# A change to a kernel

A Trainium2 kernel in raw Bass. Each change is traced through the code before it is run; then its result is given, and at the end why.

## The inputs

From the reference program:

~~~python
D_MODEL = 1024
BATCH = 1
SEQ = 256
DEPTH = 1
MIX_WIDTH = D_MODEL
N_MLSTM_HEADS = 4
MLSTM_HEAD_DIM = 128
MLSTM_WIDTH = N_MLSTM_HEADS * MLSTM_HEAD_DIM
N_SB_HEADS = 8
SB_HEAD_DIM = 64
SB_WIDTH = N_SB_HEADS * SB_HEAD_DIM
CONV_WIDTH = 4
MLSTM_CHUNK = 128
SB_BLOCK = 128
PROJ_WIDTH = 4 * MLSTM_WIDTH + 2 * N_MLSTM_HEADS + 3 * SB_WIDTH
PROJ_SPLITS = (2 * MLSTM_WIDTH, 3 * MLSTM_WIDTH, 4 * MLSTM_WIDTH,
               4 * MLSTM_WIDTH + N_MLSTM_HEADS, 4 * MLSTM_WIDTH + 2 * N_MLSTM_HEADS)
MEM_TOKENS = 256
N_XATTN_HEADS = 4
XATTN_HEAD_DIM = D_MODEL // N_XATTN_HEADS
PEER_HEADS = 8
PEER_N_KEYS = 128
PEER_N_EXPERTS = PEER_N_KEYS * PEER_N_KEYS
PEER_TOPK = 16
PEER_QUERY_DIM = 256
PEER_HALF = PEER_QUERY_DIM // 2
PEER_CHUNK = 128
EPS = 1e-6
DEPTH_2 = 2
N_META = 16
D_CONV = 512
CONV_A_WIDTH = 3
DN_HEADS = 4
DN_HEAD_DIM = 128
DN_DIM = DN_HEADS * DN_HEAD_DIM
DN_CONV_WIDTH = 4
DN_CHUNK = 64
D_MIX = D_CONV + DN_DIM
SWA_HEADS = 16
SWA_KV_HEADS = 4
def setup_inputs(seed=0):
    out = dict(first_inputs(seed))
    for name, value in second_inputs(seed + 1).items():
        if name != "x":
            out[name + "_2"] = value
    return out
def setup_inputs(seed=0):
    import zlib
    import numpy as np
    out = dict(_drawn_inputs(seed))
    spreads = {}
    factors = {'conv_b': 2.932,
     'igate_b': 64.0,
     'mlstm_norm_g': 3.519,
     'sb_norm_g': 3.438,
     'xattn_norm_g': 8.0,
     'mem_norm_g': 8.0,
     'ffn_norm_g': 7.608,
     'dn_norm_w_2': 3.315,
     'swa_q_norm_w_2': 8.0,
     'swa_k_norm_w_2': 8.0,
     'swa_sinks_2': 8.0}
    for name, (base, spread) in spreads.items():
        noise = np.random.default_rng([zlib.crc32(name.encode()), seed]).standard_normal(out[name].shape)
        drawn = base * np.exp(spread * noise) if base else spread * noise
        out[name] = __import__('jax').numpy.asarray(drawn.astype(out[name].dtype))
    for name, factor in factors.items():
        out[name] = (out[name] * factor).astype(out[name].dtype)
    return out
~~~

## The kernel

This version passes the check below. Parts that the changes do not touch are left out, as marked.

~~~python
from contextlib import ExitStack
import numpy as np
import concourse.bass as bass
from concourse import mybir
F32 = mybir.dt.float32
F32R = mybir.dt.float32r
U32 = mybir.dt.uint32
ALU = mybir.AluOpType
ACT = mybir.ActivationFunctionType
AX = mybir.AxisListType
P = 128
T1 = 256
# ... lines 13 to 20 left out
CHUNKS = [(0, 16), (16, 128), (144, 128)]
HEAD = 385
LEVELS = [1, 2, 4, 8, 16, 32, 64]
# ... lines 24 to 32 left out
    at, out = 0, {}
# ... lines 34 to 71 left out
    def up(self, *key):
        assert self.marks.get(key, (self.sem,))[0] is self.sem
        self.n += 1
        self.marks[key] = (self.sem, self.n)
        self.ends[self.name] = (self.sem, self.n)
        return self.sem, 1
    def at(self, *key):
        return self.marks[key] if self.final else self.marks.get(key, (self.sem, 0))
    def now(self):
        return self.sem, self.n
    def end(self, name):
        return self.ends.get(name, (self.sem, 0)) if self.final else (self.sem, 0)
    def wait_ge(self, sem, value):
        if value and self.passed.get(sem.name, 0) < value:
            self.passed[sem.name] = value
            self.e.wait_ge(sem, value)
# ... lines 88 to 204 left out
def build(nc, d):
    top = ExitStack()
    with top:
# ... lines 208 to 211 left out
        T = Lane({s: sem(f"tensor_{s}") for s in STAGES})
        V = Lane({s: sem(f"vector_{s}") for s in STAGES})
        A = Lane({s: sem(f"scalar_{s}") for s in STAGES})
        G = Lane({s: sem(f"gpsimd_{s}") for s in STAGES})
        S = Lane({})
# ... lines 217 to 302 left out
        with ExitStack() as ph:
# ... lines 304 to 316 left out
            AT, QKD, Qm, XX, Yb = ([sbuf(ph, f"{name}{ci}", [ln] + dims + [ln if sq else P])
                                    for ci, (_, ln) in enumerate(CHUNKS)]
                                   for name, dims, sq in (("AT", [4], True), ("QKD", [4], True),
                                                          ("Qm", [2, 4], True), ("XX", [2, 4], True),
                                                          ("Yb", [4], True)))
        Kd = [bbt[0:16, :, 0:P], AT[1][:, :, :]]
        Vb = [bbt[0:16, :, P:2 * P], Yb[1][:, :, :], Yb[2][:, :, :]]
# ... lines 324 to 353 left out
        def C(name, lo=0, hi=None):
# ... lines 355 to 365 left out
        def mm(out, pairs, start=True, stop=True):
            for k, pr in enumerate(pairs):
                ins = T.e.matmul(pr[2] if len(pr) > 2 else out, pr[0], pr[1], start=(start and k == 0),
                                 stop=(stop and k == len(pairs) - 1), skip_group_check=True)
            return ins
        def tr(out, in_, n):
            return T.e.transpose(out, in_, ident[0:n, 0:n])
        def copyA(out, in_):
            return A.e.activation(out, in_, ACT.Copy, bias=0.0, scale=1.0)
# ... lines 375 to 411 left out
        def split_scalar(n):
# ... lines 413 to 415 left out
            copyA(high(n), slab(n)).then_inc(*A.up("whi", n))
# ... lines 417 to 420 left out
        def split_half_scalar(i):
            hs = slice(1024 * i, 1024 * i + 1024)
            A.wait_ge(*loaded(0))
            copyA(high(0)[:, hs], slab(0)[:, hs]).then_inc(*A.up("whi", 0, i))
# ... lines 425 to 625 left out
        def mlstm_tensor(h, s):
            ea, ex, b0, b1 = lstm_bufs(h)
            if s == 0:
# ... lines 629 to 636 left out
                mm(b0[:, :], [(bsel(h), mrow.rearrange("p a t -> p (a t)"))]).then_inc(*T.up("mb", h))
# ... lines 638 to 646 left out
            elif s == 7:
# ... lines 648 to 652 left out
                mm(None, [(vtok[:, 0, hc], ea[:, 0:T1], b0[:, 0:T1]), (vtok[:, 1, hc], ea[:, T1:384], b0[:, P:T1])])
                mm(None, [(C("ones"), ea[:, 0:T1], b0[:, T1:512]), (C("ones"), ea[:, T1:384], b0[:, T1 + P:512])]).then_inc(*T.up("lN", h))
# ... lines 655 to 657 left out
        def mlstm_vector(h, s):
            ea, ex, b0, b1 = lstm_bufs(h)
            e0 = ex[:, 0:T1]
            if s == 2:
# ... lines 662 to 664 left out
                stt(ea[:, 0:T1], b0[:, 0:T1], ccol[:, 0, h:h + 1], NMI[:, 0:T1], ALU.add, ALU.add).then_inc(*V.up("t0", h))
            elif s == 3:
                stt(ea[:, T1:384], b0[:, P:T1], ccol[:, 1, h:h + 1], NMI[:, T1:384], ALU.add, ALU.add).then_inc(*V.up("t1", h))
# ... lines 668 to 671 left out
            elif s == 8:
                V.wait_ge(*T.at("lN", h))
                V.wait_ge(*A.at("tx", h))
                V.e.tensor_tensor(e0, b0[:, T1:512], e0, ALU.max).then_inc(*V.up("m0", h))
            elif s == 9:
                V.wait_ge(*V.at("m0", h))
                stt(e0, b0[:, T1:512], -1.0, e0, ALU.mult, ALU.max).then_inc(*V.up("m1", h))
# ... lines 679 to 685 left out
            elif s == 12:
                V.wait_ge(*V.at("m3", h))
                V.e.tensor_tensor(e0, b0[:, 0:T1], e0, ALU.mult).then_inc(*V.up("num", h))
# ... lines 689 to 693 left out
        def mlstm_scalar(h, s):
            ea, ex, b0, b1 = lstm_bufs(h)
# ... lines 696 to 698 left out
            elif s == 5:
                A.wait_ge(*V.at("t1", h))
                act(ex[:, 0:T1], b0[:, T1:2 * T1], ACT.Exp).then_inc(*A.up("tx", h))
# ... lines 702 to 765 left out
        def stick_scalar(h, s):
# ... lines 767 to 776 left out
            elif s == 10:
                A.wait_ge(*T.at("sO", h))
                copyA(qs[lo:hi, p, :], b[lo:hi, 0:T1]).then_inc(*A.up("so", h))
# ... lines 780 to 1056 left out
        def unit_scalar(h, n, s):
# ... lines 1058 to 1062 left out
            elif s == 9:
# ... lines 1064 to 1066 left out
                copyA(O[n][0][:, 2 * h:2 * h + 2, :], b[:, 0:T1].rearrange("p (a t) -> p a t", a=2)).then_inc(*A.up("xh", h, n))
# ... lines 1068 to 1194 left out
        def xat_scalar_item(x):
            what = x[0]
            if what == "mixp":
# ... lines 1198 to 1200 left out
                copyA(MM[0][:, c, :], mixed[:, c, :]).then_inc(*A.up("mixhi", c))
# ... lines 1202 to 1225 left out
            elif what == "hh":
                _, n, half = x
                A.wait_ge(*T.at("ht", n, half))
                copyA(HP[0][:, 4 * half:4 * half + 4, n * P:n * P + P], B[(6, 2)[n] + half][:, :].rearrange("p (c t) -> p c t", c=4)).then_inc(*A.up("hh", n, half))
# ... lines 1230 to 1631 left out
        NL = [[i for i, q in enumerate(LEVELS) if q < ln] for _, ln in CHUNKS]
        CSTEPS = [9 + 4 * (len(x) - 1) for x in NL]
# ... lines 1634 to 1638 left out
        HALVES = (slice(0, 64), slice(64, P))
        CBANK = [(B[6], B[7]), (B[2], B[3]), (B[4], B[5])]
        RBANK = [(None, B[3], B[4], B[5]), (B[6], B[7], B[2], B[3]), (B[4], B[5], None, B[6])]
# ... lines 1642 to 1708 left out
        def part2_scalar(c):
            A.wait_ge(*T.at("pj", "w_in2", 13, 1))
            A.wait_ge(*V.at("mix2", c))
            copyA(HH[0][:, c, :], sqT[:, c, :]).then_inc(*A.up("m2hi", c))
# ... lines 1713 to 1778 left out
                V.wait_ge(*T.at("ob", k))
                o_ = kbt[:, k, :]
                stt(o_, o_, vcol("dn_g", 0), B[2 + k][:, 0:T2], ALU.mult, ALU.mult).then_inc(*V.up("on", k))
                V.wait_ge(*V.now())
                V.wait_ge(*A.at("z", k))
                V.e.tensor_tensor(sqT[:, 4 + k, :], o_, sqT[:, 4 + k, :], ALU.mult).then_inc(*V.up("mix2", 4 + k))
        def delta_scalar(what, h, s):
            if what == "unit":
                q = h
                if s == 0 and q == 1:
                    unit_squares(1)
                elif s == 2:
                    A.wait_ge(*T.at("usum", q))
                    A.wait_ge(*G.at("nrm_zero"))
                    act(nrm4[:, q, :], B[2 + 3 * q][0:4, 0:T2], ACT.Sqrt, bias=eps[0:4, :]).then_inc(*A.up("uroot", q))
            elif what == "bd" and s == 1:
                b = B[2 + h][:, 0:T2]
                A.wait_ge(*T.at("bd", h))
                A.wait_ge(*T.at("usum", 0))
                copyA(bbt[:, h, :], b).then_inc(*A.up("tb", h))
                act(ebT[:, h, :], b, ACT.Exp).then_inc(*A.up("tx2", h))
            elif what == "out" and s == 0:
                A.wait_ge(*A.at("o", 2))
                act(kbe[:, :, :], kbt[:, :, :], ACT.Square).then_inc(*A.up("osq"))
            elif what == "out" and s == 2:
                A.wait_ge(*T.at("osum"))
                act(nrm4[:, 0, :], B[7][0:4, 0:T2], ACT.Sqrt, bias=eps[0:4, :], scale=1.0 / 128).then_inc(*A.up("oroot"))
        def chunk_tensor(ci, s):
            (s0, ln), (b0, b1) = CHUNKS[ci], CBANK[ci]
            w = slice(s0, s0 + ln)
            Q4, X4, Y4 = Qm[ci], XX[ci], Yb[ci]
            X, XT = X4[:, 0, :, :], X4[:, 1, :, :]
            def at(b, h):
                return b[0:ln, h * ln:h * ln + ln]
            if s == 1:
                T.wait_ge(*V.at("tv", 3))
                T.wait_ge(*A.at("tx2", 3))
                for h in range(4):
                    ins = mm(at(b0, h), [(qkv[:, 4 + h, w], kbt[:, h, w])])
                ins.then_inc(*T.up("kk", ci))
            elif s == 2:
                for h in range(4):
                    ins = mm(at(b1, h), [(qkv[:, 4 + h, w], qkv[:, h, w])])
                ins.then_inc(*T.up("qk2", ci))
            elif s == 5:
                T.wait_ge(*V.at("XT", ci, 0))
                if ci:
                    for h in range(4):
                        for r in HALVES:
                            ins = mm(b0[r, 64 * h:64 * h + 64], [(XT[r, h, 0:64], ident[r, r])])
                else:
                    for h in range(4):
                        ins = tr(at(b0, h), XT[:, h, :], ln)
                ins.then_inc(*T.up("trX", ci))
            elif ci and 7 <= s < CSTEPS[ci] - 6:
                l, k = 1 + (s - 7) // 4, (s - 7) % 4
                if k == 0:
                    T.wait_ge(*(A.at("X", ci) if l == 1 else V.at("XT", ci, l - 1)))
                    T.wait_ge(*G.at("Q", ci, l))
                    for h in range(4):
                        for r in HALVES:
                            ins = mm(b1[r, 64 * h:64 * h + 64], [(Q4[r, l % 2, h, 0:64], X[r, h, 0:64])])
                    ins.then_inc(*T.up("QX", ci, l))
                elif k == 2:
                    T.wait_ge(*A.at("Y", ci, l))
                    for h in range(4):
                        for r in HALVES:
                            ins = mm(b0[r, 64 * h:64 * h + 64], [(Y4[r, h, 0:64], XT[r, h, 0:64])])
                    ins.then_inc(*T.up("YX", ci, l))
                    for h in range(4):
                        for r in HALVES:
                            ins = mm(b1[r, 64 * h:64 * h + 64], [(XT[r, h, 0:64], Y4[r, h, 0:64])])
                    ins.then_inc(*T.up("XY", ci, l))
            elif ci and CSTEPS[ci] - 6 <= s < CSTEPS[ci] - 2:
                up, lo, k = HALVES[0], HALVES[1], (s - 7) % 4
                if k == 0:
                    T.wait_ge(*V.at("XT", ci, 5))
                    for h in range(4):
                        ins = mm(b1[lo, 64 * h:64 * h + 64], [(AT[ci][up, h, 64:P], X[up, h, 0:64])])
                    ins.then_inc(*T.up("QX", ci, 6))
# ... lines 1859 to 1865 stand in the diff
                if k == 0:
                    T.wait_ge(*(A.at("X", ci) if l == 1 else V.at("XT", ci, l - 1)))
                    T.wait_ge(*G.at("Q", ci, l))
                    for h in range(4):
                        ins = mm(at(b1, h), [(Q4[:, l % 2, h, :], X[:, h, :])])
                    ins.then_inc(*T.up("QX", ci, l))
                elif k == 2:
                    T.wait_ge(*A.at("Y", ci, l))
                    for h in range(4):
                        ins = mm(at(b0, h), [(Y4[:, h, :], XT[:, h, :])])
                    ins.then_inc(*T.up("YX", ci, l))
                    if l + 1 in NL[ci]:
                        for h in range(4):
                            ins = mm(at(b1, h), [(XT[:, h, :], Y4[:, h, :])])
                        ins.then_inc(*T.up("XY", ci, l))
            elif s == CSTEPS[ci] - 2:
                T.wait_ge(*V.at("XT", ci, NL[ci][-1]))
                for h in range(4):
                    ins = tr(b0[0:ln, h * P:h * P + P], qkv[:, 8 + h, w], P)
                ins.then_inc(*T.up("trv", ci))
                if ci < 2:
                    for h in range(4):
                        ins = tr(b1[0:ln, h * P:h * P + P], qkv[:, 4 + h, w], P)
                    ins.then_inc(*T.up("trk", ci))
        def chunk_vector(ci, s):
            (s0, ln), (b0, b1) = CHUNKS[ci], CBANK[ci]
            w = slice(s0, s0 + ln)
            A4, D4, Q4, X4 = AT[ci], QKD[ci], Qm[ci], XX[ci]
            X, XT = X4[:, 0, :, :], X4[:, 1, :, :]
            if s == 0:
                for h in range(4):
                    V.wait_ge(*A.at("tb", h))
                    stt(A4[:, h, :], bbt[0:ln, h, w], cols[0:ln, ci, 0, h:h + 1], NMI[0:ln, 0:ln], ALU.subtract, ALU.add).then_inc(*V.up("dm", ci, h))
            elif s == 1 and ci < 2:
                V.e.tensor_tensor(el[0:ln, ci, 0, :], bbt[0:ln, :, s0 + ln - 1], cols[0:ln, ci, 0, :], ALU.subtract).then_inc(*V.up("el", ci))
            elif s == 3:
                V.wait_ge(*A.at("te2", ci))
                V.wait_ge(*T.at("qk2", ci))
                V.e.tensor_tensor(D4[:, :, :], heads(b1, ln), A4[:, :, :], ALU.mult).then_inc(*V.up("tqk", ci))
                if ci:
                    for i, r in enumerate(HALVES):
                        V.e.tensor_tensor(X[r, :, 64:P], heads(b0, ln)[r, :, r], A4[r, :, r], ALU.mult).then_inc(*V.up("td", ci, i))
                    up, lo = HALVES
                    V.wait_ge(*V.at("tqk", ci))
                    V.e.tensor_tensor(A4[up, :, lo], heads(b0, ln)[up, :, lo], A4[up, :, lo], ALU.mult).then_inc(*V.up("ta", ci))
                else:
                    V.wait_ge(*V.now())
                    V.e.tensor_tensor(A4[:, :, :], heads(b0, ln), A4[:, :, :], ALU.mult).then_inc(*V.up("ta", ci))
            elif s == 4 and ci:
                V.wait_ge(*V.at("ta", ci))
                V.e.tensor_tensor(Q4[:, 0, :, 0:64], X[:, :, 64:P], wide(LV[:, 0, :]), ALU.mult).then_inc(*V.up("Q0", ci))
                V.wait_ge(*V.now())
                V.e.tensor_tensor(XT[:, :, 0:64], wide(C("id64")), Q4[:, 0, :, 0:64], ALU.subtract).then_inc(*V.up("XT", ci, 0))
            elif s == 4:
                V.wait_ge(*V.at("ta", ci))
                V.e.tensor_tensor(Q4[:, 0, :, :], A4[:, :, :], wide(LV[0:ln, 0, 0:ln]), ALU.mult).then_inc(*V.up("Q0", ci))
                V.wait_ge(*V.now())
                V.e.tensor_tensor(XT, wide(ident[0:ln, 0:ln]), Q4[:, 0, :, :], ALU.subtract).then_inc(*V.up("XT", ci, 0))
            elif 7 <= s < CSTEPS[ci] - 2:
                l, k = 1 + (s - 7) // 4, (s - 7) % 4
                if k == 3 and ci and l == 6:
                    V.wait_ge(*T.at("YX", ci, 6))
                    ts(XT[HALVES[0], :, 64:P], packed(b0)[HALVES[0], :, :], -1.0, ALU.mult).then_inc(*V.up("XT", ci, 6))
                elif k == 3 and ci:
                    V.wait_ge(*T.at("XY", ci, l))
                    V.e.tensor_tensor(X[:, :, 0:64], X[:, :, 0:64], packed(b1), ALU.subtract).then_inc(*V.up("X", ci, l))
                    V.e.tensor_tensor(XT[:, :, 0:64], XT[:, :, 0:64], packed(b0), ALU.subtract).then_inc(*V.up("XT", ci, l))
                elif k == 3:
                    V.wait_ge(*T.at("YX", ci, l))
                    if l + 1 in NL[ci]:
                        V.wait_ge(*T.at("XY", ci, l))
                        V.e.tensor_tensor(X, X, heads(b1, ln), ALU.subtract).then_inc(*V.up("X", ci, l))
                    V.e.tensor_tensor(XT, XT, heads(b0, ln), ALU.subtract).then_inc(*V.up("XT", ci, l))
            elif s == CSTEPS[ci] - 1 and ci < 2:
                V.wait_ge(*T.at("trk", ci))
                V.wait_ge(*A.at("tel", ci))
                if ci == 0:
                    V.wait_ge(*G.at("Q", ci, NL[ci][-1]))
                V.e.tensor_tensor(Kd[ci], heads(b1, ln, P), el[0:ln, ci, 1, :].unsqueeze(2).to_broadcast([ln, 4, P]),
                                  ALU.mult).then_inc(*V.up("Kd", ci))
        def chunk_scalar(ci, s):
            (s0, ln), (b0, b1) = CHUNKS[ci], CBANK[ci]
            if s == 1:
                A.wait_ge(*V.at("dm", ci, 3))
                act(AT[ci][:, :, :], AT[ci][:, :, :], ACT.Exp).then_inc(*A.up("te2", ci))
                if ci < 2:
                    A.wait_ge(*V.at("el", ci))
                    act(el[0:ln, ci, 1, :], el[0:ln, ci, 0, :], ACT.Exp).then_inc(*A.up("tel", ci))
            elif s == 6:
                A.wait_ge(*T.at("trX", ci))
                if ci:
                    copyA(XX[ci][:, 0, :, 0:64], packed(b0)).then_inc(*A.up("X", ci))
                else:
# ... lines 1959 to 1965 stand in the diff
                        copyA(Yb[ci][r, :, 0:64], packed(b1)[r, :, :]).then_inc(*A.up("Y", ci, l))
                    else:
                        copyA(Yb[ci][:, :, :], heads(b1, ln)).then_inc(*A.up("Y", ci, l))
            elif s == CSTEPS[ci] - 1:
                A.wait_ge(*T.at("trv", ci))
                if ci == 0:
                    A.wait_ge(*V.at("el", 0))
                copyA(Vb[ci], heads(b0, ln, P)).then_inc(*A.up("Vb", ci))
        def chunk_gpsimd(ci, s):
            ln = CHUNKS[ci][1]
            def mask(l):
                if ci:
                    G.e.tensor_tensor(Qm[ci][:, l % 2, :, 0:64], XX[ci][:, 0, :, 64:P], wide(LV[:, l, :]), ALU.mult).then_inc(*G.up("Q", ci, l))
                else:
                    G.e.tensor_tensor(Qm[ci][:, l % 2, :, :], AT[ci][:, :, :], wide(LV[0:ln, l, 0:ln]), ALU.mult).then_inc(*G.up("Q", ci, l))
            if s == 4:
                G.wait_ge(*V.at("ta", ci))
# ... lines 1983 to 1989 stand in the diff
            s0, ln = CHUNKS[ci]
            w = slice(s0, s0 + ln)
            bw, br, bs, bo = RBANK[ci]
            if s == 0:
                T.wait_ge(*V.at("St", ci - 1))
                T.wait_ge(*G.at("kbe"))
                for h in range(4):
                    ins = mm(bw[0:ln, h * P:h * P + P], [(kbe[:, h, w], St[:, h, :])])
                ins.then_inc(*T.up("wS", ci))
            elif s == 1:
                if ci:
                    T.wait_ge(*V.at("R", ci))
                else:
                    T.wait_ge(*A.at("Vb", 0))
                    T.wait_ge(*A.at("Vb", 2))
# ... lines 2005 to 2017 stand in the diff
                if ci < 2:
                    T.wait_ge(*V.at("Kd", ci))
                    for h in range(4):
                        ins = mm(bs[:, h * P:h * P + P], [(Kd[ci][:, h, :], Vn[0:ln, h, :])])
                    ins.then_inc(*T.up("dS", ci))
                T.wait_ge(*G.at("qe"))
                for h in range(4):
                    pr = [(Vn[0:ln, h, :], QKD[ci][:, h, :])]
                    if ci:
                        pr = [(St[:, h, :], qe[:, h, w])] + pr
                    ins = mm(bo[:, h * ln:h * ln + ln], pr)
                ins.then_inc(*T.up("o", ci))
        def rec_vector(ci, s):
            s0, ln = CHUNKS[ci]
            bw, br, bs, bo = RBANK[ci]
            if s == 1 and ci:
                V.wait_ge(*T.at("wS", ci))
                V.wait_ge(*A.at("Vb", ci))
                V.e.tensor_tensor(Vb[ci], Vb[ci], bw[0:ln, :].rearrange("p (h i) -> p h i", h=4), ALU.subtract).then_inc(*V.up("R", ci))
            elif s == 4 and ci == 0:
                V.wait_ge(*T.at("dS", 0))
                V.wait_ge(*V.at("XT", 2, NL[2][-1]))
                V.e.tensor_copy(St[:, :, :], bs[:, :].rearrange("p (h i) -> p h i", h=4)).then_inc(*V.up("St", 0))
            elif s == 4 and ci == 1:
                V.wait_ge(*T.at("o", 1))
                for h in range(4):
                    stt(St[:, h, :], St[:, h, :], ebT[:, h, s0 + ln - 1:s0 + ln], bs[:, h * P:h * P + P], ALU.mult, ALU.add).then_inc(*V.up("St", 1))
        def rec_scalar(ci, s):
            s0, ln = CHUNKS[ci]
            bw, br, bs, bo = RBANK[ci]
            if s == 2:
                A.wait_ge(*T.at("XR", ci))
                if ci:
                    A.wait_ge(*T.at("o", ci - 1))
                else:
                    A.wait_ge(*V.at("XT", 2, NL[2][-1]))
                copyA(Vn[0:ln, :, :], br[0:ln, :].rearrange("p (h i) -> p h i", h=4)).then_inc(*A.up("Vn", ci))
            elif s == 4:
                A.wait_ge(*T.at("o", ci))
                A.wait_ge(*G.at("kbe"))
                copyA(kbt[:, :, s0:s0 + ln], bo[:, 0:4 * ln].rearrange("p (h i) -> p h i", h=4)).then_inc(*A.up("o", ci))
        def causal3_vector(key, acc, src, w, c):
            for q in range(2):
                stt(acc, src[:, q:q + T2], vcol(w, 3 * c + q), acc, ALU.mult, ALU.add).then_inc(*V.up(key, c, q))
                V.wait_ge(*V.now())
        def conv2_chunk(i, j):
            return 2 * i + j if i < 4 else 8 + 2 * (i - 6) + j
        def pre2_vector(i, j):
            c = conv2_chunk(i, j)
            k = c % 2
            V.wait_ge(*T.at("pj", "w_in2", i, j))
            if c > 1:
                V.wait_ge(*A.at("tap2", c - 2))
            scaled_vector(pre2[:, k, 3:3 + T2], pbank("w_in2", i, j)[:, 0:T2], "an0", T2).then_inc(*V.up("ev", "w_in2", i, j))
        def conv2_vector(c):
            k = c % 2
            V.wait_ge(*A.at("tap2", c))
            for q in range(3):
                stt(cacc2[:, k, :], pre2[:, k, q:q + T2], vcol("dn_conv", 4 * c + q), cacc2[:, k, :], ALU.mult, ALU.add).then_inc(*V.up("cw", c, q))
                V.wait_ge(*V.now())
        def tap2_scalar(i, j):
            c = conv2_chunk(i, j)
            k = c % 2
            A.wait_ge(*V.at("ev", "w_in2", i, j))
            if c > 1:
                A.wait_ge(*A.at("qkv", c - 2))
            act(cacc2[:, k, :], pre2[:, k, 3:3 + T2], ACT.Copy, scale=vcol("dn_conv", 4 * c + 3)).then_inc(*A.up("tap2", c))
        def silu2_scalar(c):
            A.wait_ge(*V.at("cw", c, 2))
            act(qkv[:, c, :], cacc2[:, c % 2, :], ACT.Silu).then_inc(*A.up("qkv", c))
        def side2_vector(i, j):
            b = pbank("w_in2", i, j)[:, 0:T2]
            if i < 6:
                V.wait_ge(*T.at("pj", "w_in2", i, j))
                V.wait_ge(*T.at("an0", "sum"))
                scaled_vector(sqT[:, 4 + 2 * (i - 4) + j, :], b, "an0", T2).then_inc(*V.up("ev", "w_in2", i, j))
            elif i in (6, 7):
                c = conv2_chunk(i, j)
                pre2_vector(i, j)
                if c > 8:
# ... lines 2098 to 2397 left out
        def ffn_scalar(l):
# ... lines 2399 to 2405 left out
            def high(c):
                A.wait_ge(*V.at("gmul", l, c))
                copyA(actT[0][:, c, 0:nt], ga[:, c % 3, 0:nt]).then_inc(*A.up("ahi", l, c))
# ... lines 2409 to 2620 left out
        def pair_scalar(k, s):
# ... lines 2622 to 2630 left out
            elif s == 8:
# ... lines 2632 to 2634 left out
                copyA(ptb[p % 5][:, 0:2 * np_, :].rearrange("p a i -> p (a i)"), B[5][:, 0:2 * np_ * P]).then_inc(*A.up("pt", k))
            elif s == 10 and n == 2:
                A.wait_ge(*T.at("aO", k))
                copyA(oT2[:, c, s0:s0 + P], ob(k)[:, 0:P]).then_inc(*A.up("o2h", k))
# ... lines 2639 to 2699 left out
        def meta_scalar(it, s):
# ... lines 2701 to 2705 left out
            elif s == 9:
                A.wait_ge(*T.at("aT", it))
                copyA(pt0[:, hs, :], B[5][0:16, 0:128].rearrange("p (h j) -> p h j", h=8)).then_inc(*A.up("pt", it))
            elif s == 11:
                A.wait_ge(*T.at("aO", it))
                v4 = ob(it)[:, 0:128].rearrange("p (c i t) -> p c i t", c=4, i=2)
                for i in range(2):
                    lo = 64 * i
                    copyA(oT2[lo:lo + 64, h0 // 2:h0 // 2 + 4, 0:16], v4[lo:lo + 64, :, i, :]).then_inc(*A.up("o2", it))
        def attended(c):
            return [o2_of(2 * c + 1), o2_of(2 * c + 2), o2_of("m0" if c < 4 else "m1")]
        def high_scalar(c):
# ... lines 2718 to 2720 left out
            copyA(HH[0][:, c, :], oT2[:, c, :]).then_inc(*A.up("sohi", c))
# ... lines 2722 to 2891 left out
        at, n = CCOL[name]
# ... lines 2893 to 2941 left out
        at, n = VCOL[name]
# ... lines 2943 to 3002 left out
~~~

## The check

Each version is built for the chip and then run in the instruction-level simulator with its race detector on. The run must end, and the outputs must be finite and agree with the reference within bounds. A version can fail by a data race, a semaphore race, a deadlock, NaN or inf, wrong values, a read of memory that it has not written, or a refusal by the build. The simulator fills memory that was never written with NaN and refuses most reads of bytes that still belong to an earlier tile. The race detector takes semaphore waits and drains, with what follows from them, as order. Queue order serves between TensorE's matmuls and transposes, except in the row-tile case below; on another engine it does not order a compute instruction's write after an earlier compute instruction's read, whatever the distance. It also counts as data races, when nothing orders them, two engines on one PSUM bank and 32-partition quadrant, reads included; two matmuls from different row tiles of one tiling mode into one bank and quadrant; and two Pool instructions in which different Q7 cores both read or both write the same 16 partitions, the cores being counted from each operand's start partition. A wait on an engine's compute instruction covers its earlier compute instructions. Most reads of SBUF or PSUM bytes last written under another tensor's name are refused, padding included.

## Change 1, to the kernel above

~~~diff
--- before.py
+++ after.py
@@ -1859,7 +1859,7 @@
                 elif k == 2:
                     T.wait_ge(*A.at("Y", ci, 6))
                     for h in range(4):
-                        ins = mm(b0[up, 64 * h:64 * h + 64], [(Y4[lo, h, 0:64], XT[lo, h, 0:64])])
+                        ins = mm(b0[up, 64 * h:64 * h + 64], [(Y4[lo, h, 0:64], XT[lo, h, 64:P])])
                     ins.then_inc(*T.up("YX", ci, 6))
             elif 7 <= s < CSTEPS[ci] - 2:
                 l, k = 1 + (s - 7) // 4, (s - 7) % 4
@@ -1959,7 +1959,10 @@
                     copyA(XX[ci][:, 0, :, :], heads(b0, ln)).then_inc(*A.up("X", ci))
             elif 7 <= s < CSTEPS[ci] - 2:
                 l, k = 1 + (s - 7) // 4, (s - 7) % 4
-                if k == 1:
+                if k == 0 and ci and l == 6:
+                    A.wait_ge(*V.at("XT", ci, 5))
+                    copyA(XX[ci][HALVES[1], 1, :, 64:P], XX[ci][HALVES[1], 1, :, 0:64]).then_inc(*A.up("dcopy", ci))
+                elif k == 1:
                     A.wait_ge(*T.at("QX", ci, l))
                     if ci:
                         r = HALVES[1] if l == 6 else slice(0, P)
@@ -1983,7 +1986,11 @@
                 mask(1)
             elif 7 <= s < CSTEPS[ci] - 2 and (s - 7) % 4 == 1:
                 l = 1 + (s - 7) // 4
-                if l + 1 in NL[ci] and l + 1 < 6:
+                if ci and l == 6:
+                    G.wait_ge(*A.at("dcopy", ci))
+                    G.e.memset(XX[ci][HALVES[1], 1, :, 0:64], 0.0).then_inc(*G.up("corner", ci))
+                    G.wait_ge(*G.now())
+                elif l + 1 in NL[ci] and l + 1 < 6:
                     G.wait_ge(*(V.at("XT", ci, 0) if l == 1 else T.at("QX", ci, l - 1)))
                     mask(l + 1)
         def rec_tensor(ci, s):
@@ -2005,13 +2012,11 @@
                     T.wait_ge(*V.at("Kd", 0))
                     T.wait_ge(*V.at("Kd", 1))
                 T.wait_ge(*V.at("XT", ci, NL[ci][-1]))
+                if ci:
+                    T.wait_ge(*G.at("corner", ci))
                 for h in range(4):
                     o = br[0:ln, h * P:h * P + P]
-                    if ci:
-                        mm(o, [(XX[ci][0:64, 1, h, :], Vb[ci][0:64, h, :])], True, False)
-                        ins = mm(br[64:P, h * P:h * P + P], [(XX[ci][64:P, 1, h, 0:64], Vb[ci][64:P, h, :])], False, True)
-                    else:
-                        ins = mm(o, [(XX[ci][:, 1, h, :], Vb[ci][:, h, :])])
+                    ins = mm(o, [(XX[ci][:, 1, h, :], Vb[ci][:, h, :])])
                 ins.then_inc(*T.up("XR", ci))
             elif s == 3:
                 T.wait_ge(*A.at("Vn", ci))
~~~

### Trace

1. The diff, hunk by hunk.
 - Tensor, level 6, k == 2: the moving operand becomes `XT[lo, h, 64:P]` instead of `XT[lo, h, 0:64]`. The output `b0[up, ...]` and mark "YX" 6 stay.
 - Scalar, level 6, k == 0: new copy of XX[ci] plane 1, partitions 64:128, from columns 0:64 to 64:128, with new mark "dcopy".
 - Gpsimd, level 6, k == 1: new wait on "dcopy", memset of plane 1, partitions 64:128, columns 0:64, mark "corner", then a self wait.
 - rec_tensor s == 1: for ci > 0 a wait on "corner". The pair of matmuls (64 rows to 128 columns, then 64 rows to 64 columns) becomes one K = 128 matmul per head into `br`.

2. Step numbers. For ci = 1 and 2, ln = 128, so NL holds levels 0 to 6 and CSTEPS = 9 + 4*6 = 33. The level loop covers s = 7 to 30. Level 1 starts at s = 7, a middle level 4 at s = 19, and level 6 at s = 27. So dcopy is at s = 27, QX 6 at 27, Y 6 and the memset at 28, YX 6 at 29, XT 6 at 30. For ci = 0, ln = 16, NL has levels 0 to 3 and CSTEPS = 21; neither `ci and l == 6` branch is reached, and rec_tensor skips the new wait. XX[0] keeps its full [16 x 16] operand.

3. Is the algebra of the single matmul right? Stationary rows k, columns m: rows 0:64 hold the upper block in columns 0:64 and the level-6 block in 64:128, written by `ts(XT[HALVES[0], :, 64:P], ...)`. Rows 64:128 formerly held the lower diagonal block packed in columns 0:64, and the old second matmul sent it to output partitions 64:128. The new layout puts that block in columns 64:128 and zeros in 0:64. Output 0:64 is then upper.T @ Vb[0:64] plus zero; output 64:128 is off-block plus lower-block product. This is the same sum.

4. Does YX 6 still read the same values, and after they are written? The bytes `XT[lo, h, 64:P]` are written only by dcopy. T waits `A.at("Y", ci, 6)`, and Y 6 is issued on A at s = 28, after dcopy at s = 27. A wait on an engine's compute instruction covers its earlier compute instructions, so dcopy is complete. The copy has bias 0 and scale 1 from the same tensor, so values are kept.

5. Is dcopy's source final? It waits `V.at("XT", ci, 5)`, the last update of `XT[:, :, 0:64]`: at level 6 V takes the branch that writes only the upper half, columns 64:P. In level 5, V waits "XY" 5, which follows the "YX" 5 matmuls on T, so the T readers of XT 0:64 are finished too.

6. Does dcopy's destination meet another access? No printed earlier access of this chunk touches plane 1, partitions 64:128, columns 64:128; the X halves at columns 64:P are plane 0. V's XT 6 write is in partitions 0:64. Source and destination columns are disjoint, so there is no overlap inside the instruction. The allocation is covered by the existing [ln, 2, 4, ln] shape. An earlier tenant of those bytes would have to be finished by phase code that is left out; XT 5 is deep in the phase.

7. Does the memset destroy bytes still needed? Readers of `XT[lo, :, 0:64]` after XT 5 are dcopy and, before the change, YX 6. YX 6 now reads 64:P, and G waits dcopy's completion. QX 6 reads X upper and AT upper only. T's level-5 readers lie before XT 5, hence before dcopy, hence before the memset. No race there.

8. Legality: the activation starts at partition 64 over 64 partitions, within SBUF, shape [64, 4, 64] on both sides. The memset is an SBUF write, which the Trainium skill's GPSIMD page lists among Pool operations. No PSUM is touched by Pool. The new matmul has K = 128, M = 128, N = 128 per head, and four heads of 128 fp32 fill one 2 KiB bank.

9. Pool instructions against each other. The check counts cores from each operand's start partition. The memset starts at 64, so core 0 writes 64:80, while a mask output starting at 0 has core 4 write 64:80. The Trainium skill's GPSIMD page says consecutive Pool instructions are no barrier between cores. Is there order on both sides?
 - After: `G.wait_ge(*G.now())` names the memset's own count, so a following Pool instruction starts after it.
 - Before, same chunk: Q 5 is awaited by T in QX 5, then A's Y 5, T's YX 5 and XY 5, V's XT 5, A's dcopy, G. Ordered.
 - Before, other chunk: suppose steps run side by side. The last mask for either chunk is `mask(5)` at s = 20, since `l + 1 < 6` stops the next. Y(2, 5) on A at s = 24 waits QX(2, 5), which waited Q(2, 5); dcopy(1) at s = 27 follows that wait on A. Ordered for chunk 2's mask as well. With ci = 0 the masks end much earlier, and its Y 3 wait on A gives the same chain.
 - The two memsets use the same start partition, so the same cores serve the same partitions.

10. What of the Pool work marked "kbe" and "qe"? Its issue place is left out. Placed ahead of the masks, it is covered by the waits on the later Q marks; placed after the memsets, it is covered by the self wait. Placed between s = 21 and 28 with nothing waiting on it, it could overlap the memset. The interleaving of chunks is also unseen. This remains the one open risk, and no printed line realises it.

11. The new wait in rec_tensor. `T.wait_ge(*G.at("corner", ci))` stands after the wait on XT 6, and corner itself follows dcopy, so all four quarters of plane 1 are ready: upper 0:64 by XT 5, upper 64:P by XT 6, lower 64:P by dcopy, lower 0:64 by the memset. Nothing unwritten enters the K = 128 read. Vb[ci] on all 128 partitions is awaited through "R" (V after `A.at("Vb", ci)`).

12. PSUM. For ci = 1, br is B[7]; for ci = 2, br is B[5]. The old code accumulated across row tiles in one bank; the new one issues one full-row matmul per head with start and stop by default. Each head is one complete matmul into its own columns, so clearing `has_written` bits loses no sum. YX 6 keeps its row tile and output half, so its bank use is unchanged.

13. Deadlock? dcopy needs V's XT 5 (s = 26) and the memset needs dcopy. Y 6 on A needs QX 6, which needs XT 5 only. V's XT 6 needs YX 6, which needs Y 6. None of these waits on "corner"; rec_tensor does, later, and so does Pool's self wait after the memset. No cycle. The marks are keyed by ci, so chunk 1 and chunk 2 have separate counts on the lanes.

14. Weighing. Values, initialisation, banks and waits close on the printed lines. The riskiest new access is the memset over `XX[ci][HALVES[1], 1, :, 0:64]`: its data side is closed by `G.wait_ge(*A.at("dcopy", ci))` with YX 6 moved to columns 64:P, and its reader by `T.wait_ge(*G.at("corner", ci))`. The residual doubt is a Pool neighbour ahead of it at a different start partition, which would be a data race. The forecast is that the version passes.

Verdict before the run: it passes the check (chance of passing: 77 in 100).

### Result

The version passed the check.

## Why change 1 passed

A near version failed with a data race:

~~~text
RaceCondition: Serialization hazard (Pool instruction with Q7 core 0 writing SBUF partitions 64-79 then Pool instruction with Q7 core 4 writing SBUF partitions 64-79): the earlier instruction is Pool instruction #300 and engine Pool is only synchronized with Pool instructions through #298 when the current instruction issues; two Q7 cores both reading, or both writing, the same 16 SBUF partitions at the same time can corrupt data and hang the Pool engine (seen on trn2 hardware). Make the Pool engine wait for the earlier instruction's completion before it issues the current one.
Earlier instruction:
[cut]
~~~

From that version to this one:

~~~diff
--- before.py
+++ after.py
@@ -1990,4 +1990,5 @@
                     G.wait_ge(*A.at("dcopy", ci))
                     G.e.memset(XX[ci][HALVES[1], 1, :, 0:64], 0.0).then_inc(*G.up("corner", ci))
+                    G.wait_ge(*G.now())
                 elif l + 1 in NL[ci] and l + 1 < 6:
                     G.wait_ge(*(V.at("XT", ci, 0) if l == 1 else T.at("QX", ci, l - 1)))
~~~

The riskiest place is the added `G.e.memset(XX[ci][HALVES[1], 1, :, 0:64], 0.0)`. Its operand starts at partition 64, so Q7 core 0 writes partitions 64-79. A Pool instruction whose operand starts at partition 0 has core 4 write those same partitions. The Trainium skill's GPSIMD page says that consecutive Pool instructions are no barrier between cores; the message states the rule that decides: the later one must not issue before the earlier one is complete.

The near version differs only by lacking `G.wait_ge(*G.now())` after the memset. Its run reports core 0 writing 64-79 in Pool instruction #300, then core 4 writing 64-79, with Pool synchronized only through #298. The core 0 start fits the memset. The listings of both instructions are cut off. The later one is likely Pool work in left-out code, since each chunk's printed masks end before its own level 6; a mask of a chunk that runs behind is not excluded, because the interleaving is not printed. With the line present, Pool waits for the memset's own count before issuing anything further.

The data side closes too. "YX" 6 now reads `XT[lo, h, 64:P]`, filled by "dcopy" ahead of `A.at("Y", ci, 6)`. The memset waits for "dcopy", and the full-height matmul waits for "corner", so it reads the lower block in columns 64:P and zeros in columns 0:64.

On a chip. No chip run of this version is shown, and a pass in the simulator leaves that open.

The trace in hindsight. The forecast was right. Step 9 decided it: it counted the cores from both start partitions and named the self wait that orders the memset before later Pool work.

Step 7 is false where it says "Readers of `XT[lo, :, 0:64]` after XT 5 are dcopy and, before the change, YX 6": the old `rec_tensor` matmul read `XX[ci][64:P, 1, h, 0:64]` as well, and the new one reads it as zeros. The conclusion holds, because "corner" orders the new read.

Step 10 rested on left-out lines for the "kbe" and "qe" work. The pass settles, for the checker, that no unordered Pool neighbour precedes the memset. Step 9's order between chunks assumed that their steps run side by side.

To carry over. When a change adds a Pool instruction whose operand starts at another partition than its Pool neighbours' operands, count the Q7 cores from each start and, where different cores both read or both write the same 16 partitions, find a completion wait or an explicit drain on both sides of it.
